# A change to a kernel

A Trainium2 kernel in raw Bass. Each change is traced through the code before it is run; then its result is given, and at the end why.

## The inputs

From the reference program:

~~~python
D_MODEL = 1024
BATCH = 1
SEQ = 256
DEPTH = 1
N_META = 16
CHUNK = 128
PAD_FRONT = CHUNK - N_META
D_MIX = D_MODEL
RET_HEADS = 4
RET_DK = D_MIX // 2 // RET_HEADS
RET_DV = D_MIX // 2 // RET_HEADS
MLSTM_HEADS = 4
MLSTM_DH = D_MIX // 2 // MLSTM_HEADS
CONV_K = 5
N_EXPERTS = 16
EC_CAPACITY = 2
D_FF = 128 * ((8 * D_MODEL // 3 + 127) // 128)
ROPE_BASE = 10000.0
EPS = 1e-6
NEG = -1e30
RET_QK = RET_HEADS * RET_DK
RET_V = RET_HEADS * RET_DV
ML_W = MLSTM_HEADS * MLSTM_DH
N_GATES = 4 * MLSTM_HEADS
PROJ_SIZES = (RET_QK, RET_QK, RET_V, RET_V, ML_W, ML_W, ML_W, ML_W, N_GATES)
PROJ_COLS = sum(PROJ_SIZES)
SPLIT_AT = tuple(int(s) for s in np.cumsum(PROJ_SIZES)[:-1])
DEPTH_2 = 2
N_EVEN = (DEPTH_2 + 1) // 2
N_ODD = DEPTH_2 // 2
NEG_INF = -1e30
Q_BLOCK = 128
FOX_WIDTH = D_MODEL // 2
FOX_HEAD_DIM = 64
FOX_HEADS = FOX_WIDTH // FOX_HEAD_DIM
SC_WIDTH = D_MODEL - FOX_WIDTH
SC_GROUPS = SC_WIDTH // 64
SC_K = 3
LRU_WIDTH = D_MODEL
LRU_BW = 256
RG_CONV_K = 4
def setup_inputs(seed=0):
    out = dict(first_inputs(seed))
    for name, value in second_inputs(seed + 1).items():
        if name != "x":
            out[name + "_2"] = value
    return out
def setup_inputs(seed=0):
    import zlib
    import numpy as np
    out = dict(_drawn_inputs(seed))
    spreads = {}
    factors = {'conv_b': 4.062,
     'g_mix_post_2': 2.719,
     'g_cross_pre_2': 3.533,
     'g_cross_post_2': 3.046,
     'g_ffn_pre_2': 2.792,
     'g_ffn_post_2': 4.259,
     'c_conv_b_2': 4.679,
     'c_b_a_2': 60.135,
     'c_b_i_2': 23.503}
    for name, (base, spread) in spreads.items():
        noise = np.random.default_rng([zlib.crc32(name.encode()), seed]).standard_normal(out[name].shape)
        drawn = base * np.exp(spread * noise) if base else spread * noise
        out[name] = jnp.asarray(drawn.astype(out[name].dtype))
    for name, factor in factors.items():
        out[name] = (out[name] * factor).astype(out[name].dtype)
    return out
~~~

## The kernel

This version passes the check below. Parts that the changes do not touch are left out, as marked.

~~~python
from contextlib import ExitStack
import numpy as np
import concourse.bass as bass
from concourse import mybir
P = 128
F32 = mybir.dt.float32
F32R = mybir.dt.float32r
U32 = mybir.dt.uint32
ALU = mybir.AluOpType
ACT = mybir.ActivationFunctionType
AX = mybir.AxisListType
D = 1024
KT = D // P
# ... lines 14 to 16 left out
TT = (T + P - 1) // P
ROWS = [min(P, T - P * i) for i in range(TT)]
# ... lines 19 to 52 left out
def constants():
# ... lines 54 to 56 left out
    c["ident"] = np.eye(P, dtype=f)
# ... lines 58 to 86 left out
def build(nc, t, out):
    with ExitStack() as ctx:
# ... lines 89 to 94 left out
        def S(name):
            if name not in sems:
                sems[name] = ctx.enter_context(nc.semaphore(name))
            return sems[name]
        bank = [ctx.enter_context(nc.psum_tensor(f"bank{i}", [P, 512], F32)) for i in range(8)]
        W = sb("weight_ring", SLOTS * SLOT)
        ident = sb("ident", P)
        ones = sb("ones", P)
# ... lines 103 to 167 left out
        mix_low = rounded("mixer_low", "arena", 0, KT * T)
# ... lines 169 to 172 left out
        def mix_high(i):
# ... lines 174 to 257 left out
        NA = len(A_CHUNKS)
# ... lines 259 to 321 left out
        for name, c in C_CHUNKS:
# ... lines 323 to 339 left out
            chunk_used.append((S("proj_ready"), entry + 1))
# ... lines 341 to 359 left out
        def proj_ready(eng, k):
            eng.wait_ge(S("proj_ready"), k + 1)
        SMALL = {"vectors": 1, "pads": 3, "half_bias": 4, "lru_rate": 5, "lru_pads": 6}
# ... lines 363 to 379 left out
        def _(sp):
            x, meta = t["x"][0], t["meta_tokens"]
            xt = tiles(xtok, TT)
            sp.dma_start(xt[META:P, 0, :], x[0:P - META, :]).then_inc(S("tokens_landed"), 16)
            sp.dma_start(xt[0:META, 0, :], meta).then_inc(S("tokens_landed"), 16)
            sp.dma_start(xt[0:META, 2, :], x[2 * P - META:SEQ, :]).then_inc(S("x_landed"), 16)
# ... lines 386 to 390 left out
            for k, (name, c) in enumerate(A_CHUNKS):
                if k >= CSLOTS:
                    sp.wait_ge(S("proj_ready"), 2 * (k - CSLOTS + 1))
# ... lines 394 to 460 left out
            for s in range(ESLOTS):
                sp.wait_ge(S("proj_ready"), 2 * last_a_use(s))
                first_gate_load(s)
                if s == 0:
                    sp.wait_ge(S("proj_ready"), 2 * NA - KT + 1)
# ... lines 466 to 537 left out
            y = out[0].rearrange("(i p) n -> p i n", p=P)
            for i in range(2):
                for half in range(2):
                    sp.wait_ge(S("x_ready"), 4 * (JUNCTIONS - 1) + 2 * i + half + 1)
                    sp.dma_start(y[:, i, 512 * half:512 * half + 512], x2[:, D * i + 512 * half:D * i + 512 * half + 512])\
                      .then_inc(S("stored"), 16)
            sp.wait_ge(S("stored"), 64)
        @block.gpsimd
        def _(pool):
            pool.wait_ge(landed(0), 16)
            pool.dma_start(tiles(GW[:], KT), t["w_in"][0].rearrange("(t p) n -> p t n", p=P)[:, :, 4096:4112])\
                .then_inc(S("gate_w_landed"), 16)
            for name, dst in (("dist_fwd", dist_fwd), ("dist_bwd", dist_bwd), ("dirs", dirs), ("bar_fwd", bar_fwd), ("bar_bwd", bar_bwd)):
                pool.dma_start(dst, t[name]).then_inc(S("tables_landed"), 16)
            for name, dst in (("cos", cosT), ("sin", sinT)):
                pool.dma_start(dst, t[name]).then_inc(S("rotary_landed"), 16)
            for n in range(2):
                pool.dma_start(b_gates[n], t["b_gates"].rearrange("a (r c) -> (a r) c", c=1)[8 * n:8 * n + 8])\
                    .then_inc(S("bias_landed"), 16)
            pool.dma_start(b_fox, t["ab_b_f_2"].rearrange("a (r c) -> (a r) c", c=1)).then_inc(S("bias_landed"), 16)
            pool.dma_start(iota_col, t["iota_col"]).then_inc(S("bias_landed"), 16)
            dec = DEC.rearrange("p (h i l) -> p h i l", h=H, i=TT)
            for n in range(H * TT):
                h, i = n // TT, n % TT
                pool.wait_ge(S("decay_exps"), 2 * (n + 1))
                pool.tensor_tensor(dec[:, h, i, :], dec[:, h, i, :], moT[:, (n % 2) * T:(n % 2 + 1) * T], ALU.mult)\
                    .then_inc(S("decay_product"), 1)
                pool.wait_ge(S("decay_product"), n + 1)
                blk = dec[0:ROWS[i], h, i, P * i:P * i + ROWS[i]]
                pool.tensor_tensor(blk, blk, ident[0:ROWS[i], 0:ROWS[i]], ALU.add).then_inc(S("pool_mixer"), 1)
            for n in range(8):
                pt = tiles(SQ[:, (n % 2) * 816:(n % 2 + 1) * 816], TT)
                lo, hi = (P, T) if n % 2 == 0 else (0, P)
                pool.wait_ge(S("m_probs"), n + 1)
                if n:
                    pool.wait_ge(S("num_ready"), n)
                pool.tensor_tensor(key_sum[:, lo:hi], pt[:, 0, lo:hi], pt[:, 1, lo:hi], ALU.add).then_inc(S("pool_mixer"), 1)
                pool.wait_ge(S("pool_mixer"), unit_sum_ready(n) - 1)
                if n % 2 == 0:
                    lo = 2 * P
                part = key_sum[0:ROWS[2], lo:hi]
                pool.tensor_tensor(part, part, pt[0:ROWS[2], 2, lo:hi], ALU.add).then_inc(S("pool_mixer"), 1)
            pool.wait_ge(S("proj_ready"), 2 * NA)
            pool.dma_start(iota_row, t["iota_row"]).then_inc(S("iota_landed"), 16)
            pool.wait_ge(S("utok_ready"), 2 * TT)
            pool.memset(choice_tables, 0.0).then_inc(S("pool_steps"), 1)
            pool.wait_ge(S("pool_steps"), 1)
            tr4 = token_rows.rearrange("p (j e c) -> p j e c", j=TT, e=EXP)
            a3 = tiles(aff, TT)
            pool.wait_ge(S("aff_ready"), 1)
            for j in range(TT):
                r = ROWS[j]
                pool.tensor_copy(tr4[0:r, j, :, 0], iota_col[0:r, j:j + 1].to_broadcast([r, EXP]))
                last = pool.tensor_copy(tr4[0:r, j, :, 1], a3[0:r, j, :])
            last.then_inc(S("pool_steps"), 1)
            for q in range(1, 4):
                pool.wait_ge(S("norm_squares"), KT + q + 1)
                pool.wait_ge(S("pool_steps"), q + 1)
                pool.tensor_tensor(mem_squares[:, 0:512], mem_squares[:, 0:512], mem_squares[:, 512 * q:512 * q + 512], ALU.add)\
                    .then_inc(S("pool_steps"), 1)
            pool.wait_ge(S("pool_steps"), 5)
            pool.tensor_tensor(mem_squares[:, 0:256], mem_squares[:, 0:256], mem_squares[:, 256:512], ALU.add).then_inc(S("pool_steps"), 1)
            pool.wait_ge(S("fox_tables"), 32)
            pool.tensor_copy(fox_pick, fpick).then_inc(S("fox_tables"), 1)
        @block.tensor
        def _(pe):
            def weights_a(k):
                pe.wait_ge(S("weights_high"), k + 1)
                pe.wait_ge(S("weights_low"), k + 1)
            pe.wait_ge(S("ones_ready"), 1)
            for n in range(24):
                pe.matmul(bank[7][:, 0:P], ones[:], ones[:], start=True, stop=True)
            pe.wait_ge(S("tokens_landed"), 32)
            for n in range(10):
                pe.matmul(bank[7][:, 0:P], ones[:], ones[:], start=True, stop=True)
            def turn_x(i, j):
                return pe.transpose(bank[i][:, P * j:P * j + ROWS[j]], xnorm[0:ROWS[j], j, P * i:P * i + P],
                                    ident[0:ROWS[j], 0:ROWS[j]])
            pe.wait_ge(S("ident_landed"), 16)
            pe.wait_ge(S("x_steps"), 2)
# ... lines 618 to 654 stand in the diff
                    weights_a(k)
                pe_bank_free(pe, A_FIRST[n])
                if n < 4:
                    pe.wait_ge(S("mix_low"), n + 1)
                high, low = tiles(high_slot(k), KT), tiles(low_slot(k), KT)
                c = slice(P * (n % 2), P * (n % 2) + P)
                for part in range(3):
                    for i in range(KT):
                        last = pe.matmul(bank[pj.entries[A_FIRST[n]][0]][:, 0:T], (high, low, high)[part][:, i, c],
                                         mix_low[:, T * i:T * i + T] if part == 2 else mix_high(i),
                                         start=(part == 0 and i == 0), stop=(part == 2 and i == KT - 1))
                last.then_inc(S("proj_ready"), 1)
            def project_a(first, last_chunk):
                for n in range(2 * first, 2 * last_chunk):
# ... lines 669 to 681 stand in the diff
            pe.wait_ge(S("mix_low"), MIX_GATES)
            gw = tiles(gw_split, KT)
            for part, end in ((0, 104), (1, 40)):
                for i in range(KT):
                    last = pe.matmul(bank[4][0:end, 0:T], gw[:, i, 0:end], mix_low[:, T * i:T * i + T] if part else mix_high(i),
                                     start=(part == 0 and i == 0), stop=(i == KT - 1), skip_group_check=True)
            last.then_inc(S("gates_ready"), 1)
            def values_to_tokens(src, dst_bank):
                s3 = tiles(src, H)
                for j in range(TT):
                    for h in range(H):
                        last = pe.transpose(bank[dst_bank + j][0:ROWS[j], P * h:P * h + P],
                                            s3[:, h, P * j:P * j + ROWS[j]], ident[:])
                    last.then_inc(S("values_ready"), 1)
            for n in range(4):
                project_tile(12 + n)
                stream_transposes(2 * n, 2)
            pe.wait_ge(S("proj_taken_act"), 12)
            pe.wait_ge(S("gates_taken"), 1)
            pe.wait_ge(S("stream_taken"), KT)
            values_to_tokens(mvT, 4)
            for n in range(2 * H):
                project_tile(16 + n)
                if n == 4:
                    pe.wait_ge(S("values_taken"), TT)
                    pe.wait_ge(S("gate_rows_ready"), 1)
                    for j in range(TT):
                        last = pe.transpose(bank[4][0:ROWS[j], 8 * j:8 * j + 8], Bb[0:8, P * j:P * j + ROWS[j]], ident[0:8, 0:8])
                    last.then_inc(S("acol_ready"), 1)
            pe.wait_ge(S("proj_taken_act"), 24)
            values_to_tokens(rvT, 1)
            qk = tiles(QK, 8)
            mv3 = tiles(mv, TT)
            def scores(q, k, gate, sem):
                pe.wait_ge(*gate)
                for j in range(TT):
                    last = pe.matmul(bank[4 + j][0:ROWS[j], 0:T], k[:, P * j:P * j + ROWS[j]], q, start=True, stop=True)
                last.then_inc(S(sem), 1)
            def span(d, j):
                return (P * j, T) if d == 0 else (0, min(T, P * (j + 1)))
            def head_sum(src, dst_bank, sem):
                pe.matmul(bank[dst_bank][:, 0:T], ones[:], src, start=True, stop=True).then_inc(S(sem), 1)
            hm3 = tiles(HM, H)
            def hm_mean(h):
                pe.wait_ge(S("hm_ready"), h + 1)
                if h:
                    pe.wait_ge(S("hm_rates"), h)
                head_sum(hm3[:, h, :], 7, "hn_mean")
            def hm_variance(h):
                pe.wait_ge(S("hn_squares"), h + 1)
                head_sum(head_square, 7, "hn_var")
            pe.wait_ge(S("acol_taken"), 1)
            scores(qk[:, 0, :], qk[:, H, :], (S("qk_ready"), 8), "m_scores")
            for n in range(8):
                h, d = n // 2, n % 2
                project_tile(24 + n)
                if n == 0:
                    pe.wait_ge(S("values_taken"), 2 * TT)
                pt = tiles(SQ[:, (n % 2) * 816:(n % 2 + 1) * 816], TT)
                pe.wait_ge(S("m_probs"), n + 1)
                if n:
                    pe.wait_ge(S("unit_out"), n)
                order = list(range(TT)) if d == 0 else list(range(TT))[::-1]
                for j in order:
                    lo, hi = span(d, j)
                    pe.matmul(bank[2][:, lo:hi], mv3[0:ROWS[j], j, P * h:P * h + P], pt[0:ROWS[j], j, lo:hi],
                              start=(j == order[0]), stop=(j == order[-1]))
                pe.wait_ge(S("pool_mixer"), unit_sum_ready(n))
                if d == 0:
                    pe.matmul(bank[3][:, 0:P], ones[:], pt[:, 0, 0:P], start=True, stop=True)
                    last = pe.matmul(bank[3][:, P:T], ones[:], key_sum[:, P:T], start=True, stop=True)
                else:
                    pe.matmul(bank[3][:, 0:P], ones[:], key_sum[:, 0:P], start=True, stop=True)
                    pe.matmul(bank[3][:, P:T], ones[0:ROWS[2], :], pt[0:ROWS[2], 2, P:T], start=True, stop=False)
                    last = pe.matmul(bank[3][:, P:2 * P], ones[:], pt[:, 1, P:2 * P], start=False, stop=True)
                last.then_inc(S("num_ready"), 1)
                if d == 1 and n < 7:
                    scores(qk[:, h + 1, :], qk[:, H + h + 1, :], (S("m_probs"), n + 1), "m_scores")
                if n >= 2 and d == 0:
                    hm_mean(h - 1)
# ... lines 762 to 811 left out
            def out_part(n, first, end):
                k = 16 + n // 2
                if n % 2 == 0 and first == H:
                    weights_a(k)
                if first == H:
# ... lines 817 to 819 left out
                for part in range(3):
                    for i in range(first, end):
                        if n == 0 and part != 1:
                            pe.wait_ge(S("mix_high" if part == 0 else "mix_low"), MIX_HEADS + (i - H if i >= H else i + H) + 1)
                        last = pe.matmul(bank[pj.entries[A_OUT[n]][0]][:, 0:T], (high, low, high)[part][:, i, c],
                                         mix_low[:, T * i:T * i + T] if part == 2 else mix_high(i),
                                         start=(first == H and part == 0 and i == H),
                                         stop=(first == 0 and part == 2 and i == H - 1))
                if first == 0:
                    last.then_inc(S("proj_ready"), 1)
# ... lines 830 to 844 left out
            def rows_of_u(n):
                j, half = n // 2, n % 2
                b = UTOK_BANKS[n]
                for i in range(4):
                    last = pe.transpose(bank[b][0:ROWS[j], P * i:P * i + P], u23[:, 4 * half + i, P * j:P * j + ROWS[j]], ident[:])
                last.then_inc(S("utok_ready"), 1)
            def token_sums():
                for j in range(TT):
                    last = pe.matmul(bank[7][0:ROWS[j], j:j + 1], SQ[:, P * j:P * j + ROWS[j]], ones[:, 0:1],
# ... lines 854 to 872 left out
            for n in range(2 * TT):
                if n == 4:
                    pe.wait_ge(S("aff_ready"), 1)
                    a3 = tiles(aff, TT)
                    for m in range(TT):
                        last = pe.transpose(bank[5][0:EXP, P * m:P * m + ROWS[m]], a3[0:ROWS[m], m, :], ident[0:ROWS[m], 0:ROWS[m]])
# ... lines 879 to 882 left out
            for b in range(4):
                pe.wait_ge(S("utok_taken"), b + 1)
                for i in range(2):
                    for j in range(2):
                        last = pe.transpose(bank[b][:, 256 * i + P * j:256 * i + P * j + P],
                                            m3[:, j, P * (2 * b + i):P * (2 * b + i) + P], ident[:])
                last.then_inc(S("utok_ready"), 1)
            ht3 = tiles(hT[:], KT)
            for n in range(4):
                t, half = n // 2, n % 2
                pe.wait_ge(S("utok_taken"), 6 + n)
                for i in range(4):
                    at = META + P * t
                    last = pe.transpose(bank[STREAM_BANKS[n]][:, P * i:P * i + P], ht3[:, 4 * half + i, at:at + P], ident[:])
                last.then_inc(S("utok_ready"), 1)
            for n in range(4):
                pe.matmul(bank[7][:, 0:P], ones[:], ones[:], start=True, stop=True)
            for at, src in ((EXP, picked), (0, running)):
                if at == 0:
                    for n in range(2):
                        pe.matmul(bank[7][:, 0:P], ones[:], ones[:], start=True, stop=True)
                pe.wait_ge(S("choice_steps"), 2 - at // EXP)
                for j in range(TT):
                    c = 288 + 2 * EXP * j + at
                    last = pe.transpose(bank[5][0:ROWS[j], c:c + EXP], src[0:EXP, P * j:P * j + ROWS[j]], ident[0:EXP, 0:EXP])
# ... lines 908 to 943 left out
            def rows_to_features():
                for i in range(4):
                    last = pe.transpose(bank[7][:, P * i:P * i + P], xs_tok[:, P * i:P * i + P], ident[:])
# ... lines 947 to 990 left out
            for n in range(4):
                pe.matmul(bank[7][:, 0:P], ones[:], ones[:], start=True, stop=True)
            gather_first()
            for b in range(2):
                pe.wait_ge(S("rows_taken"), b + 1)
                for i in range(2):
                    last = pe.transpose(bank[7 - 2 * b][:, P * i:P * i + P], xs_tok[:, P * (2 * b + i):P * (2 * b + i) + P], ident[:])
# ... lines 998 to 1000 left out
            for e in range(EXP):
                pe.wait_ge(S("xs_taken"), e + 2 if e else 1)
                hidden(e, 0, "gate_used", 1)
                if e == 0:
                    pe.wait_ge(S("pool_steps"), 6)
                    row_slots(0)
                    pe.matmul(bank[7][:, 0:256], ones[:], mem_squares[:, 0:256], start=True, stop=True).then_inc(S("norm_sum"), 1)
# ... lines 1008 to 1013 left out
                for j in range(HF):
                    if j == 8 and e + 1 < EXP:
                        row_slots(e + 1)
                    last = pe.transpose(bank[j // 4][:, P * (j % 4):P * (j % 4) + P], hid3[:, :, j], ident[:])
# ... lines 1018 to 1050 left out
            for n in range(18):
                pe.matmul(bank[7][:, 0:P], ident[:], ident[:], start=True, stop=True)
            xh, xl = tiles(x_high, KT), tiles(x_low, KT)
            def to_features(j, t):
                for half in range(2):
                    pe.wait_ge(S("xn_ready"), 4 * j + 2 * t + half + 1)
                    for i in range(4):
                        at = D * t + 512 * half + P * i
                        last = pe.transpose(feature_bank(j, t, half)[:, P * i:P * i + P], YG[:, at:at + P], ident[:])
# ... lines 1060 to 1073 left out
            def in_part(key, chunk, halves=(0, 1)):
# ... lines 1075 to 1082 left out
                if 1 in halves:
                    last.then_inc(S("proj_ready"), 1)
            def token_part(dst, chunk, t, fresh=None):
                high, low = weights(chunk, KT, False)
                part = NA + split_index[c_index[chunk]] + 1
                tok = slice(P * t, P * t + P)
                for n in range(3):
                    if t == 0 and n < 2:
                        pe.wait_ge(S("weights_low" if n else "weights_high"), part)
# ... lines 1092 to 1098 left out
            def turn(j, b, key):
                pe.wait_ge(S("turn_taken"), 2 * j - 2 + b + 1)
                dst = bank[pj.entries[C[key]][0]]
                for half in range(2):
                    for t in range(2):
                        at = 512 * b + 256 * t + P * half
                        last = pe.transpose(dst[:, 256 * half + P * t:256 * half + P * t + P], YG[:, at:at + P], ident[:])
                last.then_inc(S("proj_ready"), 1)
# ... lines 1107 to 1112 left out
            def out_half(key, j, t, half, y, first=False, last=False, used=False):
# ... lines 1114 to 1117 left out
                done = three_passes(acc_bank(j, t, half)[:], [((yh[:, jj, tok], yl[:, jj, tok]), (high[:, jj, c], low[:, jj, c]))
                                                              for jj in range(2)], first, last, True)
# ... lines 1120 to 1128 left out
            def out_ready(high, low, count):
                pe.wait_ge(S(high), count)
                pe.wait_ge(S(low), count)
            to_features(0, 0)
            def v_part(c, t, fresh=None):
                last = token_part(bank[pj.entries[C["ab", c]][0]], ("ab", c), t, fresh)
                if t:
                    last.then_inc(S("proj_ready"), 1)
# ... lines 1137 to 1163 left out
            def fox_transposes(n):
# ... lines 1165 to 1168 left out
                for b in range(3):
                    last = pe.transpose(bank[7][:, P * b:P * b + P], e[:, P * b:P * b + P], ident[:])
# ... lines 1171 to 1218 left out
            out_pair(("ab_out", 2), 1, 0, mixed(2), first=True)
# ... lines 1220 to 1223 left out
            out_pair(("ab_out", 2), 1, 1, mixed(2), first=True, used=True)
# ... lines 1225 to 1233 left out
            def cross_attention(L):
# ... lines 1235 to 1250 left out
                def transposes(h):
# ... lines 1252 to 1255 left out
                    for qi in range(2):
                        for m in range(2):
                            last = pe.transpose(bank[6][:, 256 * m + P * qi:256 * m + P * qi + P],
                                                src[:, 256 * qi + P * m:256 * qi + P * m + P], ident[:])
# ... lines 1260 to 1279 left out
                turn(j, 0, query(0)[0])
                in_part(*query(2), (0,))
                turn(j, 1, query(1)[0])
# ... lines 1283 to 1295 left out
                out(0, 0, first=True)
                values(2)
                out(0, 1, first=True, used=True)
# ... lines 1299 to 1308 left out
            def ffn(L):
                j = 2 + 3 * L
                in_after_junction(j, [(f"gate{L}", 0), (f"up{L}", 0)])
                turn(j, 0, ("gate", L, 0))
                in_part(("gate", L, 1), (f"gate{L}", 1), (0,))
                turn(j, 1, ("up", L, 0))
# ... lines 1315 to 1328 left out
                for c in range(n - 3):
                    out(c, 0, first=c == 0)
                    out(c, 1, first=c == 0, used=True)
# ... lines 1332 to 1344 left out
            turn(3, 0, ("c_in", 4))
            in_part(*c_in(6), (0,))
            turn(3, 1, ("c_in", 5))
# ... lines 1348 to 1353 left out
            def lru_gates(b):
                pe.wait_ge(S("lru_conv"), 2 * b + 2)
                for k in (b, 4 + b):
# ... lines 1357 to 1363 left out
                    last.then_inc(S("proj_ready"), 1)
# ... lines 1365 to 1369 left out
            for c, t in ((0, 0), (0, 1), (1, 0), (2, 0), (3, 0), (1, 1), (2, 1)):
                if t == 0:
                    out_ready("mixed_high", "mixed_low", 8 + c + 1)
                out_pair(("c_out", c), 4, t, mixed(c), first=c == 0, last=c == 3, used=t == 1)
# ... lines 1374 to 1379 left out
        def _(act):
# ... lines 1381 to 1390 left out
            act.dma_start(ident[:], t["ident"]).then_inc(S("ident_landed"), 16)
# ... lines 1392 to 1406 left out
            xt = tiles(xtok, TT)
            def x_square(j):
                r = ROWS[j]
                after(act.activation(SQ[0:r, 0:D], xt[0:r, j, :], ACT.Square, scale=1.0 / 32, accum_out=stat[0:r, j:j + 1]))
# ... lines 1411 to 1422 left out
            for i in range(KT):
                act.wait_ge(S("xt_ready"), i + 1)
                act.wait_ge(S("small_ready"), SMALL["vectors"])
                act.activation(mix_high(i), bank[i][:, 0:T], ACT.Copy, scale=vec("mix_norm_g", i)).then_inc(S("mix_high"), 1)
            cast_a_to(2)
            act.wait_ge(S("gate_w_landed"), 16)
            act.wait_ge(S("small_ready"), SMALL["vectors"])
            act.activation(gw_high, gw_raw, ACT.Copy).then_inc(S("mix_high"), 1)
# ... lines 1431 to 1457 left out
            def take(k, dst, func=ACT.Copy, scale=1.0, src=None):
                proj_ready(act, k)
# ... lines 1460 to 1462 left out
            def values(dst, first, count):
                d3 = tiles(dst, TT)
                for j in range(TT):
                    act.wait_ge(S("values_ready"), count + j + 1)
                    act.activation(d3[0:ROWS[j], j, :], bank[first + j][0:ROWS[j], :], ACT.Copy).then_inc(S("values_taken"), 1)
            act.wait_ge(S("small_ready"), SMALL["pads"])
            mv_T, mo_T, rq_T, rk_T, rv_T, rg_T = (tiles(x, H) for x in (mvT, moT, rqT, rkT, rvT, rgT))
            for k in range(24):
# ... lines 1471 to 1477 left out
                if 12 <= k < 16:
                    for i in range(2 * k - 24, 2 * k - 22):
                        act.wait_ge(S("xt_ready"), KT + i + 1)
# ... lines 1481 to 1489 left out
                if k == 15:
                    act.wait_ge(S("xt_ready"), 2 * KT)
# ... lines 1492 to 1559 left out
            def head_high(first):
                for n in range(first, first + H):
                    i = H + n if n < H else n - H
                    act.wait_ge(S("y_ready"), n + 1)
                    act.activation(mix_high(i), hm3[:, n, :] if n < H else u3[:, i, :], ACT.Copy).then_inc(S("mix_high"), 1)
# ... lines 1565 to 1612 left out
            def take_rows(count):
                act.wait_ge(S("rows_ready"), count)
                act.activation(xs_tok, bank[6][:], ACT.Copy).then_inc(S("rows_taken"), 1)
            def take_xs(count):
                act.wait_ge(S("xs_ready"), count)
# ... lines 1618 to 1847 left out
            def ffn(L):
# ... lines 1849 to 1854 left out
                for k in range(FT // 2):
                    n = L * (FT // 2) + k
                    proj_ready(act, C["gate", L, k])
# ... lines 1858 to 1876 left out
            def take_recurrent(k, c):
                entry = C["c_in", c]
                proj_ready(act, entry)
# ... lines 1880 to 1885 left out
            act.wait_ge(S("small_ready"), SMALL["lru_pads"])
# ... lines 1887 to 1892 left out
            def gelu_in(k):
                entry = C["c_in", k]
                proj_ready(act, entry)
# ... lines 1896 to 1907 left out
            def take_gates(b):
                for k, dst, hb in ((b, ta, half_a), (4 + b, ti, half_i)):
                    proj_ready(act, C["c_gates", k])
# ... lines 1911 to 1924 left out
            for half in range(2):
                part = ta[:, 1024 * half:1024 * half + 1024]
                after(act.activation(part, part, ACT.Ln, scale=-1.0, bias=tiny))
                act.activation(part, part, ACT.Exp, scale=0.5).then_inc(S("log_terms"), 1)
# ... lines 1929 to 1952 left out
        def _(dve):
# ... lines 1954 to 1963 left out
            dve.memset(ones[:], 1.0).then_inc(S("ones_ready"), 1)
# ... lines 1965 to 1975 left out
            xt = tiles(xtok, TT)
            dve.wait_ge(S("x_landed"), 32)
            dve.scalar_tensor_tensor(out=xnorm[:, 2, :], in0=xt[:, 1, :], scalar=1.0 / D, in1=xt[:, 1, :],
                                     op0=ALU.mult, op1=ALU.mult, accum_out=stat[:, 1:2]).then_inc(S("x_steps"), 1)
            dve.wait_ge(S("x_steps"), 1)
            for j in range(TT):
                dve.wait_ge(S("x_rate"), j + 1)
                dve.tensor_scalar(xnorm[0:ROWS[j], j, :], xt[0:ROWS[j], j, :], stat[0:ROWS[j], 3 + j:4 + j], None, ALU.mult)\
# ... lines 1984 to 1987 left out
            last.then_inc(S("small_ready"), 1)
            dve.wait_ge(S("small_ready"), SMALL["vectors"])
            def low_part(i):
                dve.wait_ge(S("mix_high"), i + 1)
                dve.scalar_tensor_tensor(out=mix_low[:, T * i:T * i + T], in0=bank[i][:, 0:T], scalar=vec("mix_norm_g", i),
                                         in1=mix_high(i), op0=ALU.mult, op1=ALU.subtract).then_inc(S("mix_low"), 1)
# ... lines 1994 to 1999 left out
            dve.wait_ge(S("mix_high"), MIX_GATES)
            dve.tensor_tensor(gw_low, gw_raw, gw_high, ALU.subtract).then_inc(S("mix_low"), 1)
            qkp, qk = tiles(QKP, 8), tiles(QK, 8)
            dve.memset(qkp[:, :, 0:PAD], 0.0).then_inc(S("small_ready"), 1)
            dve.memset(qkp[:, :, PAD + T:2 * PAD + T], 0.0).then_inc(S("small_ready"), 1)
            dve.tensor_scalar(half_a, VC[:, B_A_AT:B_A_AT + 8], 0.5, None, ALU.mult)
            dve.tensor_scalar(half_i, VC[:, B_A_AT + 8:B_A_AT + 16], 0.5, None, ALU.mult).then_inc(S("small_ready"), 1)
# ... lines 2007 to 2014 left out
            dve.tensor_scalar(n4sp, n2sp, 2.0, None, ALU.mult).then_inc(S("small_ready"), 1)
# ... lines 2016 to 2163 left out
            def head_low(n):
                i = H + n if n < H else n - H
                dve.wait_ge(S("mix_high"), MIX_HEADS + n + 1)
                dve.tensor_tensor(mix_low[:, T * i:T * i + T], hm3[:, n, :] if n < H else u3[:, i, :], mix_high(i),
                                  ALU.subtract).then_inc(S("mix_low"), 1)
# ... lines 2169 to 2191 left out
            after(dve.tensor_tensor(logit_rows, ident[:, 0:EXP], ident[:, 32:32 + EXP], ALU.add))
            after(dve.tensor_tensor(logit_rows, logit_rows, ident[:, 64:64 + EXP], ALU.add))
            dve.tensor_tensor(logit_rows, logit_rows, ident[:, 112:112 + EXP], ALU.add)
# ... lines 2195 to 2216 left out
            for i in range(KT):
                k = A_OUT[i]
                proj_ready(dve, k)
# ... lines 2220 to 2449 left out
            def short_convolution(t):
                entry = C["ab", 10 + t // 2]
                dve.wait_ge(S("proj_taken_act"), taken_after("act", C["ab", 8 + t // 2]))
                proj_ready(dve, entry)
# ... lines 2454 to 2539 left out
            def ffn(L):
                g0, next_at = c_index[f"gate{L}", 0], c_index[f"down{L}", FT // 2 - 1] + 1
                split_weights_to(g0 + 5)
                for k in range(FT // 2):
# ... lines 2544 to 2549 left out
                    proj_ready(dve, ku)
# ... lines 2551 to 2563 left out
            dve.memset(lup3[:, :, 0:3], 0.0).then_inc(S("small_ready"), 1)
# ... lines 2565 to 2656 left out
~~~

## The check

Each version is built for the chip and then run in the instruction-level simulator with its race detector on. The run must end, and the outputs must be finite and agree with the reference within bounds. A version can fail by a data race, a semaphore race, a deadlock, NaN or inf, wrong values, a read of memory that it has not written, or a refusal by the build. The simulator fills memory that was never written with NaN and refuses most reads of bytes that still belong to an earlier tile. The race detector takes semaphore waits and drains, with what follows from them, as order. Queue order serves between TensorE's matmuls and transposes, except in the row-tile case below; on another engine it does not order a compute instruction's write after an earlier compute instruction's read, whatever the distance. It also counts as data races, when nothing orders them, two engines on one PSUM bank and 32-partition quadrant, reads included; two matmuls from different row tiles of one tiling mode into one bank and quadrant; and two Pool instructions in which different Q7 cores both read or both write the same 16 partitions, the cores being counted from each operand's start partition. A wait on an engine's compute instruction covers its earlier compute instructions. Most reads of SBUF or PSUM bytes last written under another tensor's name are refused, padding included.

## Change 1, to the kernel above

~~~diff
--- before.py
+++ after.py
@@ -618,37 +618,38 @@
             for i in range(KT):
                 turn_x(i, 0)
             pe.wait_ge(S("x_steps"), 3)
-            turn_x(0, 1)
-            turn_x(1, 1)
+            for i in range(4):
+                turn_x(i, 1)
             pe.wait_ge(S("vec_landed"), 16 * sum(len(g) for g in VEC_ROWS))
             for j, n in enumerate(VEC_COUNT):
                 last = pe.transpose(bank[7][:, T + P * j:T + P * j + n], vrow[0:n, P * j:P * j + P], ident[0:n, 0:n])
             last.then_inc(S("vec_ready"), 1)
+            for i in range(4, KT - 1):
+                turn_x(i, 1)
+            pe.wait_ge(S("small_ready"), SMALL["vectors"])
+            turn_x(KT - 1, 1)
             pe.wait_ge(S("x_steps"), 4)
-            turn_x(0, 2).then_inc(S("xt_ready"), 1)
-            turn_x(1, 2).then_inc(S("xt_ready"), 1)
-            for i in range(2, KT):
-                if i == KT - 1:
-                    pe.wait_ge(S("small_ready"), SMALL["vectors"])
-                turn_x(i, 1)
+            for i in range(KT - 1):
                 turn_x(i, 2).then_inc(S("xt_ready"), 1)
+            for n in range(8):
+                pe.matmul(bank[7][:, 400:464], ones[:], ones[:, 0:64], start=True, stop=True)
+            turn_x(KT - 1, 2).then_inc(S("xt_ready"), 1)
             def project_first():
                 high, low = tiles(high_slot(0), KT), tiles(low_slot(0), KT)
                 pe.wait_ge(S("weights_high"), 1)
+                pe.wait_ge(S("mix_low"), 2)
                 for part in range(3):
                     if part == 1:
                         pe.wait_ge(S("weights_low"), 1)
-                    for n in range(2):
-                        if part == 0:
-                            pe.wait_ge(S("mix_low"), n + 1)
-                        for i in range(KT):
-                            if n == 0 and part != 1:
-                                pe.wait_ge(S("mix_high" if part == 0 else "mix_low"), i + 1)
+                    for i in range(KT):
+                        if part != 1:
+                            pe.wait_ge(S("mix_high" if part == 0 else "mix_low"), i + 1)
+                        for n in range(2):
                             last = pe.matmul(bank[pj.entries[A_FIRST[n]][0]][:, 0:T], (high, low, high)[part][:, i, P * n:P * n + P],
                                              mix_low[:, T * i:T * i + T] if part == 2 else mix_high(i),
                                              start=(part == 0 and i == 0), stop=(part == 2 and i == KT - 1))
-                        if part == 2:
-                            last.then_inc(S("proj_ready"), 1)
+                            if part == 2 and i == KT - 1:
+                                last.then_inc(S("proj_ready"), 1)
             def project_tile(n):
                 k = n // 2
                 if n % 2 == 0:
@@ -669,13 +670,16 @@
                     project_tile(n)
             def stream_transposes(first, count):
                 xt = tiles(xtok, TT)
+                def turn(i, j):
+                    return pe.transpose(bank[6 + i % 2][:, P * j:P * j + ROWS[j]], xt[0:ROWS[j], j, P * i:P * i + P],
+                                        ident[0:ROWS[j], 0:ROWS[j]])
                 for i in range(first, first + count):
                     if i >= 2:
                         pe.wait_ge(S("stream_taken"), i - 1)
-                    for j in range(TT):
-                        last = pe.transpose(bank[6 + i % 2][:, P * j:P * j + ROWS[j]], xt[0:ROWS[j], j, P * i:P * i + P],
-                                            ident[0:ROWS[j], 0:ROWS[j]])
-                    last.then_inc(S("xt_ready"), 1)
+                    turn(i, 0)
+                    turn(i, 1)
+                for i in range(first, first + count):
+                    turn(i, 2).then_inc(S("xt_ready"), 1)
             project_first()
             project_a(1, 6)
             pe.wait_ge(S("mix_high"), MIX_GATES)
~~~

### Trace

1. The hunks, in order.
   - Hunk 1a: `turn_x(i, 1)` now runs for i = 0..3 before the vector transposes, for 4..6 after them, and for 7 after `small_ready`. Banks 0..7, columns 128:256, source `xnorm`.
   - Hunk 1b: `turn_x(i, 2)` runs for i = 0..6, each raising `xt_ready`. Eight new matmuls go to `bank[7][:, 400:464]`. Then `turn_x(7, 2)` raises it an eighth time.
   - Hunk 1c: `project_first` waits for `mix_low` 2 at the start. The tile loop n is now innermost, and the `proj_ready` increments sit at part 2, i = 7.
   - Hunk 2: `stream_transposes` does blocks 0 and 1 of both tiles of a pair first, then block 2 of each, raising `xt_ready`. Banks 6 and 7, semaphore `stream_taken`.

2. Shapes. `pt` is 816 = 3·272 columns wide, so T = 272, TT = 3, ROWS = [128, 128, 16], KT = 8. `turn_x(i, j)` fills columns 0:128, 128:256 and 256:272 of bank i. The vector transposes fill bank 7 from 272 and, for j = 1, from 400.

3. Is each `xnorm` block written before it is read? VectorE raises `x_steps` once for the statistic, then once per j. Value 2 means block 0, 3 means block 1, 4 means block 2. All `turn_x(i, 1)` follow `x_steps` 3 and all `turn_x(i, 2)` follow `x_steps` 4. Closed by these two waits for blocks 1 and 2, and by the wait for `x_steps` 2 for block 0.

4. Can PE's wait on `small_ready` 1, now ahead of every `xt_ready` increment, close a cycle? PE raises `vec_ready` before it. The VectorE code printed before `last.then_inc(S("small_ready"), 1)` waits for `x_landed`, `x_steps` and `x_rate`. Its first printed use of bank i comes later, in `low_part`, behind `mix_high`. ScalarE's `xt_ready` waits come in the loop after the square sums. Lines 1984 to 1987 are left out. They hold the end of the `tensor_scalar` statement and whatever produces `last`, between `x_steps` and `small_ready`, and nothing printed ties them to `xt_ready`. No cycle in the printed lines: loads → x_steps → vec copy → small_ready → PE → xt_ready → ScalarE.

5. The new matmuls write columns 400:464 of bank 7, which overlap the second vector transpose. Are those vectors still needed in PSUM? `small_ready` 1 is the signal that VectorE has taken them, and PE waits for it before `turn_x(7, 1)`, itself a bank 7 write. The eight matmuls follow on the same queue. ScalarE also scales by `vec("mix_norm_g", i)`, but after `small_ready`, and VectorE later reads `VC`, so the users take the vectors from SBUF. No value is lost.

6. Do the new matmuls damage `turn_x(7, 0)` and `turn_x(7, 1)`, already in columns 0:256? The Trainium skill's PSUM page says a starting matmul clears bits over the bank and not data. Columns 0:256 keep their bytes, and `turn_x(7, 2)` needs no accumulation. Readers take `bank[i][:, 0:T]`, which ends at 272. Columns 400:464 are not read by them.

7. Is bank 7 read by another engine during those matmuls? ScalarE reads bank 7 only after `xt_ready` 8, raised by `turn_x(7, 2)`, which comes after the matmuls. VectorE's `low_part(7)` waits for `mix_high` 8. The operands `ones[:]` and `ones[:, 0:64]` are covered by PE's earlier wait on `ones_ready`. The output is 64 columns in one bank, within 512. Legal.

8. Bank conflicts in banks 0..6. At i = 0, `turn_x(0, 2)` raises `xt_ready` to 1 and ScalarE reads bank 0. PE's later writes are to banks 1, 2 and so on. Formerly `turn_x(i, 1)` came just before `turn_x(i, 2)`; now it is earlier, so bank i is complete at count i+1. At i = 3 the count 4 covers bank 3; at i = 7 the count is 8. The total is still 8, which the stream section's `KT + i + 1` expects.

9. Do the reordered writes cross row tiles? All operands start at partition 0: `xnorm[0:16]`, `ident[0:16, 0:16]`, `vrow[0:n]`. None starts at another row tile, so queue order among TensorE writes serves.

10. `project_first`, bank reuse. `mix_low` 2 means VectorE has finished reading banks 0 and 1, and each such read waited for ScalarE's `mix_high`. Tile n's bank used to be gated by `mix_low` n+1, for n = 0 and 1. One wait for 2 covers both. It can be met: all eight `xt_ready` increments are already issued, and `low_part(0)` and `low_part(1)` need nothing from PE beyond them.

11. Does alternating n break accumulation? Entries of `pj` are left out. The old order already opened tile 1's group in part 0 while tile 0's awaited parts 1 and 2. In one bank, tile 1's start would have overwritten tile 0's sums, so a passing version needs two banks. Now the order is (i=0: n=0, 1), (i=1: n=0, 1), and so on. Each group starts at part 0, i = 0 and stops at part 2, i = 7. Within a tile the sum order is unchanged, part by part and i by i.

12. Operand readiness there. Part 0, i = 0 waits for `mix_high` 1; i = 4 for 5; i = 7 for 8. Part 2 waits for `mix_low` i+1 in the same way. Part 1 rereads `mix_high` and waits for `weights_low` 1. The waits now precede both n, so tile 1 is covered too.

13. `proj_ready`. At part 2, i = 7, n = 0 raises it to 1 and n = 1 to 2. Matmuls complete in program order by the skill's TensorE page, so 1 means tile 0 is whole. The reader of its bank then meets PE only in the other tile's bank. `project_tile(2)` follows with counts unchanged.

14. Did any overwrite rely on the old meaning of a signal? `vec_ready` now covers more transposes, `xt_ready` k covers every block 1 plus block 2 of the first k, and `proj_ready` 1 covers nearly all of both tiles. Each signal implies at least the reads it implied before, so no reader of `xnorm`, the weights or `mix_low` loses cover.

15. `stream_transposes`, first call (0, 2): turns (0,0), (0,1) to bank 6, (1,0), (1,1) to bank 7, no waits; then (0,2) gives `xt_ready` 9 and (1,2) gives 10. Second call (2, 2): i = 2 waits for `stream_taken` 1, i = 3 for 2, both now before `xt_ready` 11. Could 2 depend on 11? ScalarE at k = 12 handles i = 0, 1 on 9 and 10, both raised in the previous call. Last call (6, 2): waits 5 and 6 need tiles 4 and 5, whose counts 13 and 14 came in the call before. No deadlock.

16. Bank use there: after `xt_ready` 11 ScalarE may read bank 6 while PE writes `turn(3, 2)` in bank 7. Bank 6 is next written for i = 4, after `stream_taken` 3. Bank 7's i = 5 waits for 4. Each bank's previous tile is i-2, whose taking makes the count i-1. This closes. The inner name `turn` is local to that function, and the later `turn(j, b, key)` is unaffected.

17. Weighing. The riskiest access is the new matmul output at `bank[7][:, 400:464]`, over vector data and beside finished transposes. It is closed by `pe.wait_ge(S("small_ready"), SMALL["vectors"])` before it and the eighth `xt_ready` after it. What stays open is only the unseen lines 1984 to 1987 and the `pj` table. No fault was found, and the forecast is a pass.

Verdict before the run: it passes the check (chance of passing: 90 in 100).

### Result

The version passed the check. It also gave the right result on a Trainium2 chip.

## Why change 1 passed

A near version failed with a data race:

~~~text
PsumBankConflict: PSUM bank conflict (core 0): Activation READ(bank7) and the earlier PE WRITE(bank7) both use PSUM bank 7, partitions 0-31, and nothing orders them: the earlier instruction is PE instruction #68 and engine Activation is only synchronized with PE instructions through #60.
Prior Instruction I-999 :  PE Matmult out=[dt.float32@bank7_set+400:[[512, 128], [1, 64]]] in=[dt.float32@ones_set:[[128, 128], [1, 64]], dt.float32@ones_set:[[128, 128], [1, 128]]] start_tensor_calc=True stop_tensor_calc=True tile_size=(128, 128) tile_position=(0, 0) 
[cut]
~~~

From that version to this one:

~~~diff
--- before.py
+++ after.py
@@ -630,8 +630,9 @@
             turn_x(KT - 1, 1)
             pe.wait_ge(S("x_steps"), 4)
-            for i in range(KT):
+            for i in range(KT - 1):
                 turn_x(i, 2).then_inc(S("xt_ready"), 1)
             for n in range(8):
                 pe.matmul(bank[7][:, 400:464], ones[:], ones[:, 0:64], start=True, stop=True)
+            turn_x(KT - 1, 2).then_inc(S("xt_ready"), 1)
             def project_first():
                 high, low = tiles(high_slot(0), KT), tiles(low_slot(0), KT)
~~~

The riskiest place is bank 7. The eight matmuls to `bank[7][:, 400:464]` share a bank with `turn_x(KT - 1, 2)`, whose increment releases ScalarE to read `bank[i][:, 0:T]` at i = 7. Here the loop stops at `range(KT - 1)`, the matmuls follow, and `turn_x(KT - 1, 2).then_inc(S("xt_ready"), 1)` comes last. ScalarE's wait for `xt_ready` 8 thus covers them, since a wait on an engine's compute instruction covers its earlier compute instructions.

The near version raised the eighth `xt_ready` first. Its message has Activation synchronized with PE only through #60, while the conflicting write at bank7+400 is #68. The distance of eight fits the eight matmuls after the last increment. Columns 400:464 and 0:272 are disjoint, but the rule is per bank and 32-partition quadrant, reads included. The message and the Trainium skill's PSUM page agree on this.

The vector data in that bank is protected by the wait for `small_ready` before `turn_x(KT - 1, 1)`. A start clears bits and not data, so columns 0:256 survive. In `project_first`, the wait for `mix_low` 2 covers the reads of banks 0 and 1, and the waits at i + 1 precede both tiles. The stream's waits 5 and 6 need counts 13 and 14, raised in the previous call.

The trace in hindsight. The forecast was right. Step 7 decided it: ScalarE reads bank 7 only after `xt_ready` 8, which `turn_x(7, 2)` raises after the matmuls. The near version shows that this order is what counts.

One sentence of step 8 is too wide: `turn_x(i, 1)` formerly came just before `turn_x(i, 2)` only for i = 2..7. For i = 0 and 1 the vector transposes and the wait for `x_steps` 4 already stood between. Its conclusion, that bank i is complete at count i+1, still holds.

Step 4 rested on left-out VectorE lines before `small_ready`; the run ended, so no cycle lies there. Step 5 took from the same lines that the vectors had been copied out; the passing outputs settle it. Step 11 inferred two banks without the `pj` table. Step 15 wrote "no waits" for the first stream call and did not name what frees banks 6 and 7 there: the earlier wait for `mix_low` at `MIX_GATES`, which covers the bank reads of `low_part`.

To carry over. When filler matmuls are added to a PSUM bank that another engine is about to read, check that the increment releasing that reader sits on the last filler or on a TensorE compute instruction after it, or that a wait otherwise orders the fillers and the read, even if the columns are disjoint.
